# A change to a kernel

A Trainium2 kernel in Tile for eight cores. Each change is traced through the code before it is run; then its result is given, and at the end why.

## The inputs

From the reference program:

~~~python
D_MODEL = 1024
BATCH = 1
SEQ = 1024
DEPTH = 1
GRID_W = 64
D_CONV = 512
CONV_WIDTH = 31
N_HEADS = 8
HEAD_DIM = 64
D_ATTN = N_HEADS * HEAD_DIM
WIN_H_MAX = 8
WIN_W = 16
N_EXPERTS = 64
TOP_K = 8
N_GROUPS = 8
TOPK_GROUPS = 4
D_EXPERT = 256
D_SHARED = 256
ROUTE_SCALE = 2.5
DISPATCH_BLOCK = 128
EPS = 1e-6
SPLITS = (D_CONV, 2 * D_CONV, 2 * D_CONV + D_ATTN, 2 * D_CONV + 2 * D_ATTN,
          2 * D_CONV + 3 * D_ATTN, 2 * D_CONV + 3 * D_ATTN + D_MODEL)
D_IN = 2 * D_CONV + 3 * D_ATTN + 2 * D_MODEL
kernel_name = 'hybrid_conformer_natten_moe_block'
_drawn_inputs = setup_float32
def setup_float32(seed: int = 0) -> dict:
    key = jax.random.key(0)
    ks = jax.random.split(key, 24)
    L = DEPTH
    f32 = jnp.float32
    def nrm(k, shape, scale):
        return jax.random.normal(k, shape, f32) * scale
    return {
        'x': nrm(ks[0], (BATCH, SEQ, D_MODEL), 1.0),
        'norm_mix_g': 1.0 + nrm(ks[1], (L, D_MODEL), 0.02),
        'w_in': nrm(ks[2], (L, D_MODEL, D_IN), D_MODEL ** -0.5),
        'q_norm_g': 1.0 + nrm(ks[3], (L, HEAD_DIM), 0.02),
        'k_norm_g': 1.0 + nrm(ks[4], (L, HEAD_DIM), 0.02),
        'rpb': nrm(ks[5], (L, N_HEADS, 2 * WIN_H_MAX - 1, 2 * WIN_W - 1), 0.5),
        'conv_dw_w': nrm(ks[6], (L, CONV_WIDTH, 1, D_CONV), CONV_WIDTH ** -0.5),
        'conv_dw_b': nrm(ks[7], (L, D_CONV), 0.02),
        'conv_ln_g': 1.0 + nrm(ks[8], (L, D_CONV), 0.02),
        'conv_ln_b': nrm(ks[9], (L, D_CONV), 0.02),
        'w_conv_out': nrm(ks[10], (L, D_CONV, D_MODEL), D_CONV ** -0.5),
        'w_attn_out': nrm(ks[11], (L, D_ATTN, D_MODEL), D_ATTN ** -0.5),
        'w_o': nrm(ks[12], (L, D_MODEL, D_MODEL), D_MODEL ** -0.5),
        'norm_ffn_g': 1.0 + nrm(ks[13], (L, D_MODEL), 0.02),
        'w_router': nrm(ks[14], (L, D_MODEL, N_EXPERTS), D_MODEL ** -0.5),
        'router_bias': nrm(ks[15], (L, N_EXPERTS), 0.01),
        'w_exp_gate': nrm(ks[16], (L, N_EXPERTS, D_MODEL, D_EXPERT), D_MODEL ** -0.5),
        'w_exp_up': nrm(ks[17], (L, N_EXPERTS, D_MODEL, D_EXPERT), D_MODEL ** -0.5),
        'w_exp_down': nrm(ks[18], (L, N_EXPERTS, D_EXPERT, D_MODEL), D_EXPERT ** -0.5),
        'w_sh_gate': nrm(ks[19], (L, D_MODEL, D_SHARED), D_MODEL ** -0.5),
        'w_sh_up': nrm(ks[20], (L, D_MODEL, D_SHARED), D_MODEL ** -0.5),
        'w_sh_down': nrm(ks[21], (L, D_SHARED, D_MODEL), D_SHARED ** -0.5),
    }
def setup_float32(seed=0):
    import zlib
    import numpy as np
    out = dict(_drawn_inputs(seed))
    spreads = {}
    factors = {'q_norm_g': 2.783, 'k_norm_g': 2.877}
    for name, (base, spread) in spreads.items():
        noise = np.random.default_rng([zlib.crc32(name.encode()), seed]).standard_normal(out[name].shape)
        drawn = base * np.exp(spread * noise) if base else spread * noise
        out[name] = __import__('jax').numpy.asarray(drawn.astype(out[name].dtype))
    for name, factor in factors.items():
        out[name] = (out[name] * factor).astype(out[name].dtype)
    return out
def setup_inputs():
    return {k: jnp.asarray(v).astype(jnp.bfloat16) for k, v in setup_float32(0).items()}
~~~

## The kernel

This version passes the check below. Parts that the changes do not touch are left out, as marked.

~~~python
import numpy as np
import ml_dtypes
from concourse import bass, mybir
from concourse.replica_groups import get_cc_xor_peer_info
BF = mybir.dt.bfloat16
F16 = mybir.dt.float16
F32 = mybir.dt.float32
ALU = mybir.AluOpType
ACTF = mybir.ActivationFunctionType
AX = mybir.AxisListType
EPS = 1e-6
BIG = 1e30
C8 = ("core_a", "core_b", "hbm")
GROUP = [list(range(8))]
CAP = 32
FULL = CAP
LAST = 4
def input_shard_spec():
    return {
        "x": (None, C8, None),
        "rpb": (None, C8, None, None),
        "conv_dw_w": (None, None, None, C8),
        "conv_dw_b": (None, C8),
    }
def kernel(tc, ins, outs):
# ... lines 26 to 29 left out
    V, A, G = nc.vector, nc.scalar, nc.gpsimd
    def after(inst, earlier):
        tc.add_manual_dep(inst.ins, earlier.ins.name,
                          mybir.DependencyInfo(mybir.DependencyClass.Sync, mybir.DependencyReason.DATA), reason="order")
    flow = []
    DEPTH = 3
    def bulk(out, in_):
        i = ld(out=out, in_=in_)
        if len(flow) >= DEPTH:
            after(i, flow[-DEPTH])
        flow.append(i)
        return i
    def bulk_rows(dst, src, step=128):
        k = src.shape[0] // 128
        q = step // 128
        v = src.rearrange("(k p) f -> p k f", p=128)
        for i in range(0, k, q):
            bulk(dst[:, i:i + q], v[:, i:i + q])
    def hold(trigger):
        flow.extend([trigger] * DEPTH)
    def exchange(dst, src, stream, behind=None, **pat):
        with tc.collective(replica_groups=GROUP, shared_outs=[dst], sems=1, stream=stream) as cc:
            inc = cc.remote_dma_broadcast_einops(dst, src, remote_sem=cc.sems[0], **pat)
            trigger = cc.last_trigger
            if behind is not None:
                tc.add_manual_dep(trigger.ins, behind.ins.name,
                                  mybir.DependencyInfo(mybir.DependencyClass.NoSync, mybir.DependencyReason.DATA), reason="order")
            cc.wait_inc(cc.sems[0], inc, acquire=[dst])
            return trigger
    def gather(moves, own):
        sems = [(tc.alloc_semaphore(f"arrived{q}", fresh=True), tc.alloc_semaphore(f"sent{q}", fresh=True)) for q, _, _, _ in moves]
        def engines(peer):
            return bin(peer.peer_dma_mask).count("1")
        def peer_of(logical, rank, arm):
            return get_cc_xor_peer_info(logical, rank, node_id_4=arm.node_id_4)
# ... lines 65 to 82 left out
    with tc.sbuf_pool(name="persist", bufs=1) as pp:
# ... lines 84 to 86 left out
        def b1(shape, dt, name, slot=None):
            if slot is None:
                slot = order[turn[0] % len(order)]
                turn[0] += 1
            return ps.tile(shape, dt, name=name, tag=f"s{slot}", bufs=1)
        def b2(shape, dt, name):
            return ps.tile(shape, dt, name=name, tag="b2", bufs=2)
        lnd = pp.tile([128, 1], F32, name="lnd")
        xo = pp.tile([128, 1024], BF, name="xo")
        ld(out=xo[:], in_=ins["x"][0])
        gm1 = pp.tile([1, 1024], BF, name="gm1")
        expo = pp.tile([128, 8], F32, name="expo")
# ... lines 99 to 101 left out
        def const(arr, dt, name):
            t = pp.tile(list(arr.shape), dt, name=name)
            src = nc.inline_tensor(arr, name=name + "_c")
            lda(out=t[:], in_=src[:, :])
            return t
# ... lines 107 to 110 left out
        c16 = const(np.concatenate([np.eye(128), np.tile(np.eye(32), (4, 1)), np.triu(np.ones((128, 128)), 1), shift,
                                    np.tile(np.arange(1, CAP + 1), (128, 1)), 2 * np.eye(128)], 1).astype(f16np), F16, "c16")
# ... lines 113 to 115 left out
        rpd = nc.dram_tensor("rpd", [17, 160], BF)
# ... lines 117 to 120 left out
        ones = pp.tile([128, 128], F16, name="ones")
        G.memset(ones[:], 1.0)
        wca = pp.tile([128, 8, 1024], BF, name="wca")
        wcv, wat = wca[:, 0:4], wca[:, 4:8]
        wo = pp.tile([128, 8, 1024], BF, name="wo")
        wsg = pp.tile([128, 8, 512], BF, name="wsg")
        wsd = pp.tile([128, 2, 1024], BF, name="wsd")
        wrt = pp.tile([128, 8, 64], BF, name="wrt")
        NPRE = 5
        weg = [pp.tile([128, 8, 512], BF, name=f"weg{e}") for e in range(NPRE)]
        wed = [pp.tile([128, 2, 1024], BF, name=f"wed{e}") for e in range(NPRE)]
        lnr = pp.tile([128, 2, 512], F16, name="lnr")
        gfb = pp.tile([128, 1024], BF, name="gfb")
        rbb = pp.tile([128, 64], BF, name="rbb")
        ctr = pp.tile([128, 8, 64], F16, name="ctr")
        atr = pp.tile([128, 8, 64], F16, name="atr")
        gr = pp.tile([128, 8, 256], F16, name="gr")
        z = pp.tile([128, 512], F16, name="z")
        zt = pp.tile([128, 512], F16, name="zt")
        zs = pp.tile([128, 512], F16, name="zs")
        cat = pp.tile([128, 8, 128], F16, name="cat")
        lnst = pp.tile([128, 16], F32, name="lnst")
        gh = pp.tile([128, 8], F32, name="gh")
        whl = lnr[:].rearrange("p i (k e) -> p i k e", e=64)
        with tc.manual_schedule(engines={mybir.EngineType.PE, mybir.EngineType.DVE, mybir.EngineType.Activation}):
            with tc.sbuf_pool(name="p1", bufs=1) as p1:
                wi = p1.tile([128, 8, 576], BF, name="wi")
                win = ins["w_in"][0].rearrange("(k p) f -> p k f", p=128)
                def wcols(parts):
                    return [ld(out=wi[:, :, off:off + width], in_=win[:, :, bass.ds(pid * width + base, width)])
                            for off, base, width in parts]
                wcols(((0, 1024, 64), (64, 1536, 64), (128, 2048, 64)))
                dwz = p1.tile([124, 2, 4, 32], BF, name="dwz")
# ... lines 154 to 163 left out
                braw = p1.tile([128, 14, 64], BF, name="braw")
                junk = p1.tile([128, 512], F16, name="junk")
                junkv = p1.tile([128, 512], BF, name="junkv")
                ss = p1.tile([128, 2], F32, name="ss")
                A.activation(junk[:], xo[:, 0:512], ACTF.Square, scale=1.0 / 32, accum_out=ss[:, 0:1])
                V.tensor_tensor_reduce(out=junkv[:], in0=xo[:, 512:1024], in1=xo[:, 512:1024], scale=1.0 / 1024, scalar=0.0,
                                       op0=ALU.mult, op1=ALU.add, accum_out=ss[:, 1:2])
                rs = p1.tile([128, 1], F32, name="rs")
                V.tensor_scalar(rs[:], ss[:, 0:1], ss[:, 1:2], EPS, op0=ALU.add, op1=ALU.add)
                G.tensor_tensor(out=rs[:], in0=rs[:], in1=expo[:, 0:1], op=ALU.pow)
                gmb = b2([128, 2, 512], F32, "gmb")
                for i in range(2):
                    mm(gmb[:, i], lhsT=ones[0:1, :], rhs=gm1[:, i * 512:(i + 1) * 512], start=True, stop=True)
                hts, htos, hxs = [], [], []
                for i in range(2):
                    hx = p1.tile([128, 512], F16, name=f"hx{i}")
# ... lines 180 to 184 left out
                    hto = p1.tile([128, 512], F16, name=f"hto{i}")
                    A.copy(hto[:], hps[:].rearrange("p k t -> p (k t)"))
                    htos.append(hto)
                    hts.append(p1.tile([128, 8, 4, 128], F16, name=f"ht{i}"))
# ... lines 189 to 199 left out
                def hcol(k, lo, hi):
                    return hts[k // 4][:, lo:hi, k % 4, :]
# ... lines 202 to 210 left out
                qg = p1.tile([64, 2], BF, name="qg")
                ld(out=qg[:, 0:1], in_=ins["q_norm_g"][0].unsqueeze(1))
                ld(out=qg[:, 1:2], in_=ins["k_norm_g"][0].unsqueeze(1))
                dwb0 = p1.tile([128, 2], BF, name="dwb0")
                for i in range(4):
                    ld(out=dwb0[i * 32:(i + 1) * 32, :], in_=ins["conv_dw_b"][0].rearrange("(g c) -> c g", g=2))
                qgf = p1.tile([64, 1], F32, name="qgf")
                dwb = p1.tile([128, 2], F32, name="dwb")
                def warm(n, ptile):
                    for _ in range(n):
                        mm(ptile[:, 0:512], lhsT=id16, rhs=xo[:, 0:512], start=True, stop=True)
# ... lines 222 to 228 left out
                lnb = p1.tile([128, 2, 512], BF, name="lnb")
# ... lines 230 to 237 left out
                def expert_loads(g, d, first):
                    loads = []
                    for dst, name in ((g[:, :, 0:256], "w_exp_gate"), (g[:, :, 256:512], "w_exp_up")):
                        src = ins[name][0].rearrange("e (k p) f -> p e k f", p=128)
                        for k in (0, 4):
                            loads.append((dst[:, k:k + 4], src[:, bass.ds(first, 1), k:k + 4].rearrange("p e k f -> p (e k) f")))
                    src = ins["w_exp_down"][0].rearrange("e (k p) f -> p e k f", p=128)
                    for k in range(2):
                        loads.append((d[:, k:k + 1], src[:, bass.ds(first, 1), k:k + 1].rearrange("p e k f -> p (e k) f")))
                    return loads
                def load_expert(e):
                    for dst, src in expert_loads(weg[e], wed[e], pid * 8 + e):
                        bulk(dst, src)
                qkf = p1.tile([128, 8, 128], F32, name="qkf")
                qn = p1.tile([128, 8, 128], F16, name="qn")
                vt = p1.tile([128, 8, 64], F16, name="vt")
                qT = p1.tile([64, 1024], F16, name="qT")
                kT = p1.tile([64, 1024], F16, name="kT")
                qss = p1.tile([128, 16], F32, name="qss")
                qrs = p1.tile([128, 16], F32, name="qrs")
                wtab = p1.tile([128, 2, 36], F16, name="wtab")
                diag = p1.tile([128, 72, 32], F16, name="diag")
# ... lines 260 to 262 left out
                def proj_qk(i, ks):
                    for t in range(i * 4, i * 4 + 4):
                        for k in ks:
                            mm(qk[i][:, t % 4 * 2:t % 4 * 2 + 2, :].rearrange("p a b -> p (a b)"), lhsT=hcol(k, t, t + 1), rhs=wi[:, k, 0:128],
                               start=(k == 0 and t % 4 == 0), stop=(k == 7 and t % 4 == 3), skip_group_check=True)
                def proj_v(ks):
                    for t in range(8):
                        for k in ks:
                            mm(vps[:, t, :], lhsT=hcol(k, t, t + 1), rhs=wi[:, k, 128:192],
                               start=(k == 0 and t == 0), stop=(k == 7 and t == 7), skip_group_check=True)
                def make_diag(g):
                    V.tensor_tensor(out=diag[:, g * 36:g * 36 + 36], in0=i32.unsqueeze(1).to_broadcast([128, 36, 32]),
                                    in1=wtab[:, g].unsqueeze(2).to_broadcast([128, 36, 32]), op=ALU.mult)
# ... lines 276 to 286 left out
                u = p1.tile([128, 2, 264], F16, name="u")
                V.memset(u[:, :, 0:4], 0.0)
                V.memset(u[:, :, 260:264], 0.0)
                uu = p1.tile([64, 1024], F16, name="uu")
                bt = p1.tile([128, 14, 64], BF, name="bt")
                bi = p1.tile([128, 9, 64], BF, name="bi")
                def square_qk(i):
                    A.activation(qkf[:, i * 4:i * 4 + 4, :].rearrange("p a b -> p (a b)"), qk[i][:].rearrange("p a b -> p (a b)"),
                                 ACTF.Square, scale=0.125)
                def rms_qk(i):
                    s8 = slice(i * 8, i * 8 + 8)
                    V.tensor_reduce(out=qss[:, s8], in_=qkf[:, i * 4:i * 4 + 4, :].rearrange("p a (b d) -> p (a b) d", d=64),
                                    axis=AX.X, op=ALU.add)
                    V.tensor_scalar(qss[:, s8], qss[:, s8], EPS, None, op0=ALU.add)
                    G.tensor_tensor(out=qrs[:, s8], in0=qss[:, s8], in1=expo[:, 0:8], op=ALU.pow)
                def norm_qk(i):
                    V.tensor_tensor(out=qn[:, i * 4:i * 4 + 4, :].rearrange("p a (b d) -> p (a b) d", d=64), in0=qk[i][:],
                                    in1=qrs[:, i * 8:i * 8 + 8].unsqueeze(2).to_broadcast([128, 8, 64]), op=ALU.mult)
                def transpose_qk(i):
                    tps = b1([128, 4, 128], F16, "tps", 3)
                    for t in range(4):
                        nc.tensor.transpose(tps[:, t, :], qn[:, i * 4 + t, :], id16)
                    cl = slice(i * 512, i * 512 + 512)
                    A.activation(qT[:, cl], tps[0:64].rearrange("p a b -> p (a b)"), ACTF.Copy, scale=qgf[:])
                    V.tensor_copy(kT[:, cl], tps[64:128].rearrange("p a b -> p (a b)"))
                aps = {}
                def proj_conv(h, ks):
                    if h not in aps:
                        aps[h] = b1([128, 512], F32, f"aps{h}", 1 + h)
                    for k in ks:
                        mm(aps[h][:], lhsT=wi[:, k, 192:320], rhs=hcol(k, h * 4, h * 4 + 4), start=k == 0, stop=k == 7)
                ths = {}
                def gate_conv(h):
                    ths[h] = p1.tile([64, 512], F16, name="th", bufs=2)
                    A.activation(ths[h][:], aps[h][64:128], ACTF.Tanh, scale=0.5)
                def gated(h):
                    V.scalar_tensor_tensor(out=uu[:, h * 512:(h + 1) * 512], in0=ths[h][:], scalar=1.0, in1=aps[h][0:64],
                                           op0=ALU.add, op1=ALU.mult)
                def phases(g):
                    for p in range(4):
                        V.tensor_copy(u[p * 32:(p + 1) * 32, g, 4:260], uu[g * 32:g * 32 + 32, bass.ds(p, 256, step=4)])
                def conv(g):
                    for j in range(9):
                        mm(cps[:, g * 256:(g + 1) * 256], lhsT=diag[:, g * 36 + j * 4:g * 36 + j * 4 + 4, :].rearrange("p q c -> p (q c)"),
                           rhs=u[:, g, j:j + 256], start=(g == 0 and j == 0), stop=(g == 1 and j == 8), skip_group_check=True)
# ... lines 332 to 344 left out
                for h in range(2):
                    V.tensor_tensor(out=bt[:, h * 7:h * 7 + 7, :], in0=fps[:, h, 0:448].rearrange("p (a b) -> p a b", a=7),
                                    in1=mask.unsqueeze(1).to_broadcast([128, 7, 64]), op=ALU.add)
                transpose_qk(0)
                norm_qk(1)
# ... lines 350 to 352 left out
                oa = p1.tile([128, 8, 64], F16, name="oa")
                blk = {}
                def rows(b):
                    if b < 2:
                        return 0, 8, bt[:, 6 - 2 * b:14 - 2 * b, :]
                    if b < 6:
                        return 2 * b - 4, 9, bi[:]
                    return 8, 8, bt[:, 14 - 2 * b:22 - 2 * b, :]
                def att_scores(b):
                    r0, nr, bias = rows(b)
                    n = nr * 64
                    sps = b2([128, 1024], F32, "sps")
                    mm(sps[:, 0:512], lhsT=qT[:, b * 128:(b + 1) * 128], rhs=kT[:, r0 * 64:r0 * 64 + 512], start=True, stop=True)
                    if nr == 9:
                        mm(sps[:, 512:576], lhsT=qT[:, b * 128:(b + 1) * 128], rhs=kT[:, r0 * 64 + 512:r0 * 64 + 576], start=True, stop=True)
                    blk[b] = sps
                def att_exp(b):
                    r0, nr, bias = rows(b)
                    n, sps = nr * 64, blk[b]
                    sm = p1.tile([128, 576], F32, name="sm", bufs=2)
                    mn = p1.tile([128, 1], F32, name="mn", bufs=2)
                    V.tensor_tensor_reduce(out=sm[:, 0:n], in0=sps[:, 0:n], in1=bias.rearrange("p a b -> p (a b)"), scale=1.0, scalar=3e38,
                                           op0=ALU.add, op1=ALU.min, accum_out=mn[:])
                    pe = p1.tile([128, 576], F16, name="pe", bufs=3)
                    sume = p1.tile([128, 1], F32, name="sume", bufs=3)
                    A.activation(pe[:, 0:n], sm[:, 0:n], ACTF.Exp, scale=-1.0, bias=mn[:], accum_out=sume[:])
                    blk[b] = (pe, sume)
                def att_transpose(b):
# ... lines 381 to 387 left out
                    pT = p1.tile([128, 5, 128], F16, name="pT", bufs=2)
# ... lines 389 to 391 left out
                    rec = p1.tile([128, 1], F32, name="rec", bufs=2)
                    V.reciprocal(rec[:], sume[:])
                    blk[b] = (pT, rec)
                def att_out(b):
                    r0, nr, _ = rows(b)
                    pT, rec = blk[b]
                    ops = b1([128, 64], F32, "ops")
                    for i in range(4):
                        mm(ops[:], lhsT=pT[:, i, :], rhs=vt[:, r0 // 2 + i, :], start=i == 0, stop=(i == 3 and nr == 8))
                    if nr == 9:
                        mm(ops[:], lhsT=pT[0:64, 4, :], rhs=vt[0:64, r0 // 2 + 4, :], start=False, stop=True)
                    A.activation(oa[:, b, :], ops[:], ACTF.Copy, scale=rec[:])
                gt = p1.tile([128, 8, 2, 128], F16, name="gt")
                gates = [(m, h, k) for m in range(2) for h in range(2) for k in range(8)]
                gtile = {}
                def gate_steps(n):
                    for m, h, k in gates[:n]:
                        if k == 0:
                            gtile[0] = b1([128, 512], F32, "gps", 0)
                        gps = gtile[0]
                        mm(gps[:], lhsT=wi[:, k, 320 + m * 128:448 + m * 128], rhs=hcol(k, h * 4, h * 4 + 4),
                           start=k == 0, stop=k == 7)
                        if k == 7:
                            A.activation(gt[:, h * 4:(h + 1) * 4, m, :], gps[:].rearrange("p (a b) -> p a b", a=4), ACTF.Tanh, scale=0.5)
                    del gates[:n]
                cv = p1.tile([64, 1024], F16, name="cv")
                cvp = p1.tile([128, 2, 256], F16, name="cvp")
                def conv_phases(g):
                    for p in range(4):
                        (G if g == 0 else V).tensor_copy(cv[g * 32:(g + 1) * 32, bass.ds(3 - p, 256, step=4)], cvp[p * 32:(p + 1) * 32, g])
# ... lines 422 to 434 left out
                wg = p1.tile([128, 8, 64], F32, name="wg")
                c2 = ctr[:].rearrange("p r f -> p (r f)")
                for b in range(8):
# ... lines 438 to 444 left out
                        def xT(c, w=1):
                            if c >= 6:
                                return xT3[:, c - 6:c - 6 + w, :]
                            if c >= 4:
                                return xT2[:, c - 4:c - 4 + w, :]
                            return xT1[:, c:c + w, :]
# ... lines 451 to 466 left out
                    else:
                        if b == 5:
                            zf = wg[:].rearrange("p a b -> p (a b)")
                            V.scalar_tensor_tensor(out=zf, in0=c2, scalar=lnst[:, 8:9], in1=lnr[:, 0], op0=ALU.subtract, op1=ALU.mult)
                            V.scalar_tensor_tensor(out=z[:], in0=zf, scalar=lnst[:, 11:12], in1=lnr[:, 1], op0=ALU.mult, op1=ALU.add)
                        gate_steps(8 if b == 5 else 4)
                        if b == 5:
                            A.activation(zt[:], z[:], ACTF.Tanh)
                    if b == 7:
                        gps2 = b1([128, 8], F32, "gps2")
                        for k in range(8):
                            mm(gps2[:, k:k + 1], lhsT=gfb[0:1, k * 128:(k + 1) * 128], rhs=ones[0:1, 0:1], start=k == 0, stop=k == 7,
                               skip_group_check=True)
                        for i in range(2):
# ... lines 481 to 492 left out
                    if b == 2:
# ... lines 494 to 496 left out
                        ct = p1.tile([128, 8, 64], F16, name="ct")
                        V.tensor_copy(ct[:], ctp[:])
                        exchange(ctr[:], ct[:], "A", rearrange="R p S f -> S p R f")
                    if b == 4:
                        V.tensor_scalar(lnr[:], lnb[:], 0.5, None, op0=ALU.mult)
                        V.bn_stats(lnst[:, 0:6], c2)
                        V.bn_aggr(lnst[:, 8:10], lnst[:, 0:6])
                        V.tensor_scalar(lnst[:, 10:11], lnst[:, 9:10], EPS, None, op0=ALU.add)
                        lnp = G.tensor_tensor(out=lnst[:, 11:12], in0=lnst[:, 10:11], in1=expo[:, 0:1], op=ALU.pow)
                    if b == 6:
                        for i in range(2):
                            part = slice(i * 256, i * 256 + 256)
                            V.scalar_tensor_tensor(out=zs[:, part], in0=zt[:, part], scalar=1.0, in1=z[:, part], op0=ALU.add, op1=ALU.mult)
                    if b == 5:
                        exchange(gr[:], gt[:].rearrange("p s m t -> p s (m t)"), "C", behind=lnp, rearrange="R p S f -> S p R f")
# ... lines 512 to 516 left out
            with tc.sbuf_pool(name="p2", bufs=1, reuse_waits="tile") as p2:
                weg.append(p2.tile([128, 8, 512], BF, name="weg5"))
                wed.append(p2.tile([128, 2, 1024], BF, name="wed5"))
# ... lines 520 to 523 left out
                for hf in range(2):
                    if hf == 1:
# ... lines 526 to 528 left out
                            nc.tensor.transpose(p5[:, k, :], a2[:, k * 128:(k + 1) * 128], id16)
                        A.copy(cat[:, 4:8, :], p5[:])
                        mT = p2.tile([128, 8, 128], F16, name="mT")
                    yc = b1([128, 4, 128], F32, "yc")
                    for k in range(4):
                        for j in range(4):
                            c0 = (hf * 4 + j) * 128
                            mm(yc[:, j, :], lhsT=wcv[:, k, c0:c0 + 128], rhs=cat[:, k, :], start=k == 0 and j == 0, stop=k == 3,
                               skip_group_check=True)
                    ycs.append(yc)
                t1s = []
                for hf in range(2):
                    t1 = p2.tile([128, 4, 128], F16, name=f"t1{hf}")
                    V.scalar_tensor_tensor(out=t1[:], in0=gr[:, hf * 4:hf * 4 + 4, 0:128], scalar=1.0, in1=ycs[hf][:], op0=ALU.add, op1=ALU.mult)
                    t1s.append(t1)
                for hf in range(2):
                    ya = b1([128, 4, 128], F32, "ya")
                    for j in range(4):
                        c0 = (hf * 4 + j) * 128
                        for k in range(4):
                            mm(ya[:, j, :], lhsT=wat[:, k, c0:c0 + 128], rhs=cat[:, 4 + k, :], start=k == 0, stop=k == 3)
                    t2 = p2.tile([128, 4, 128], F16, name="t2", bufs=2)
                    V.scalar_tensor_tensor(out=t2[:], in0=gr[:, hf * 4:hf * 4 + 4, 128:256], scalar=1.0, in1=ya[:], op0=ALU.add, op1=ALU.mult)
                    V.tensor_tensor(out=mT[:, hf * 4:hf * 4 + 4, :], in0=t1s[hf][:], in1=t2[:], op=ALU.add)
                i64f = p2.tile([128, 64], F32, name="i64f")
                G.iota(i64f[:], pattern=[[1, 64]], base=0, channel_multiplier=0, allow_small_or_imprecise_dtypes=True)
                rbh = p2.tile([128, 64], F32, name="rbh")
                V.tensor_scalar(rbh[:], rbb[:], 0.5, None, op0=ALU.add)
                x2 = p2.tile([128, 1024], F32, name="x2")
                h2 = p2.tile([128, 1024], BF, name="h2")
                x2T = cat
                x2L = gr[:, :, 0:128]
                h2T = p2.tile([128, 8, 128], F16, name="h2T")
                sq = p2.tile([128, 8, 128], BF, name="sq")
                lps = b1([128, 64], F32, "lps")
                ssp = b1([128, 1], F32, "ssp")
                def mix(cs, js):
                    for j in js:
                        for c in cs:
                            mm(xT(c)[:, 0], lhsT=wo[:, j, c * 128:(c + 1) * 128], rhs=mT[:, j, :], start=False, stop=j == 7,
                               skip_group_check=True)
                def piece(cs):
                    c = slice(cs[0], cs[-1] + 1)
                    A.activation(sq[:, c, :], xT(cs[0], len(cs)), ACTF.Square, scale=0.5)
                    V.tensor_scalar(x2T[:, c, :], xT(cs[0], len(cs)), 0.5, None, op0=ALU.mult)
                def low_piece(cs):
                    c = slice(cs[0], cs[-1] + 1)
                    V.scalar_tensor_tensor(out=x2L[:, c, :], in0=xT(cs[0], len(cs)), scalar=0.5, in1=x2T[:, c, :], op0=ALU.mult, op1=ALU.subtract)
                def logits(cs):
                    for c in cs:
                        mm(ssp[:], lhsT=sq[:, c, :], rhs=ones[:, 0:1], start=c == 0, stop=c == 7, skip_group_check=True)
                    if cs[-1] == 7:
                        token_rows(1)
                    for c in cs:
                        for i in range(2):
                            mm(lps[:], lhsT=x2T[:, c, :], rhs=whl[:, i, c, :], start=c == 0 and i == 0, stop=False, skip_group_check=True)
                xps = [b2([128, 512], F32, f"xps{n}") for n in range(2)]
                rows2 = [(n, j) for n in range(2) for j in range(-1, 8)]
                def token_rows(count):
                    for n, j in rows2[:count]:
                        hs = slice(n * 512, (n + 1) * 512)
                        mm(xps[n][:], lhsT=twoI if j < 0 else mT[:, j, :], rhs=xo[:, hs] if j < 0 else wo[:, j, hs], start=j < 0, stop=j == 7)
                        if j == 7 and n == 0:
                            A.activation(x2[:, hs], xps[n][:], ACTF.Copy, scale=0.5)
                    del rows2[:count]
                mix(range(4), range(4))
                mix(range(4), range(4, 8))
                piece(range(4))
                mix(range(4, 6), range(8))
                piece(range(4, 6))
                low_piece(range(4))
                mix(range(6, 8), range(8))
                piece(range(6, 8))
                logits(range(4))
                logits(range(4, 6))
                token_rows(1)
                logits(range(6, 8))
                token_rows(1)
                s1 = p2.tile([128, 1], F32, name="s1")
                V.tensor_scalar(s1[:], ssp[:], 1.0 / 1024, EPS, op0=ALU.mult, op1=ALU.add)
                r2 = p2.tile([128, 1], F32, name="r2")
                low_piece(range(4, 6))
                low_piece(range(6, 8))
                for c in range(8):
                    mm(lps[:], lhsT=x2L[:, c, :], rhs=whl[:, 0, c, :], start=False, stop=c == 7, skip_group_check=True)
                pw = G.tensor_tensor(out=r2[:], in0=s1[:], in1=expo[:, 0:1], op=ALU.pow)
                r2h = p2.tile([128, 1], F32, name="r2h")
                ph = G.tensor_scalar(r2h[:], r2[:], 0.5, None, op0=ALU.mult)
                sc = p2.tile([128, 64], F32, name="sc")
                A.activation(sc[:], lps[:], ACTF.Tanh, scale=r2[:])
                hg = G.tensor_tensor(out=h2T[:], in0=x2T[:], in1=gh[:].unsqueeze(2).to_broadcast([128, 8, 128]), op=ALU.mult)
                tc.add_manual_dep(hg.ins, ph.ins.name,
                                  mybir.DependencyInfo(mybir.DependencyClass.NoSync, mybir.DependencyReason.DATA), reason="order")
                A.activation(x2[:, 512:1024], gfb[:, 0:512], ACTF.Copy, scale=r2[:])
                token_rows(12)
                G.tensor_tensor(out=h2[:, 0:512], in0=x2[:, 0:512], in1=x2[:, 512:1024], op=ALU.mult)
                wsum = p2.tile([128, 1], F32, name="wsum")
                wt = p2.tile([128, 64], F32, name="wt")
                wt16 = p2.tile([128, 64], F16, name="wt16")
                hr2 = p2.tile([128, 1], F32, name="hr2")
                bs = p2.tile([128, 64], F32, name="bs")
                V.scalar_tensor_tensor(out=bs[:], in0=sc[:], scalar=0.5, in1=rbh[:], op0=ALU.mult, op1=ALU.add)
                m8 = p2.tile([128, 8, 8], F32, name="m8")
                for g in range(8):
                    V.max(out=m8[:, g, :], in_=bs[:, g * 8:(g + 1) * 8])
                gs = p2.tile([128, 8], F32, name="gs")
                V.tensor_tensor(out=gs[:], in0=m8[:, :, 0], in1=m8[:, :, 1], op=ALU.add)
                V.tensor_scalar(sc[:], sc[:], 0.5, 0.5, op0=ALU.mult, op1=ALU.add)
                V.scalar_tensor_tensor(out=hr2[:], in0=r2[:], scalar=2.0, in1=r2[:], op0=ALU.mult, op1=ALU.mult)
                g8 = p2.tile([128, 8], F32, name="g8")
                V.max(out=g8[:], in_=gs[:])
                V.tensor_scalar(gs[:], gs[:], g8[:, 3:4], -BIG, op0=ALU.is_lt, op1=ALU.mult)
                V.tensor_tensor(out=bs[:].rearrange("p (g e) -> p g e", g=8), in0=bs[:].rearrange("p (g e) -> p g e", g=8),
                                in1=gs[:].unsqueeze(2).to_broadcast([128, 8, 8]), op=ALU.add)
                V.max(out=g8[:], in_=bs[:])
                sel = p2.tile([128, 64], F16, name="sel")
                V.tensor_scalar(sel[:], bs[:], g8[:, 7:8], None, op0=ALU.is_ge)
                V.scalar_tensor_tensor(out=wt[:], in0=sel[:], scalar=1.0, in1=sc[:], op0=ALU.mult, op1=ALU.mult, accum_out=wsum[:])
                V.reciprocal(wsum[:], wsum[:])
                V.tensor_scalar(wt16[:], wt[:], wsum[:], 1.25, op0=ALU.mult, op1=ALU.mult)
                pos = b1([128, 2, 64], F32, "pos")
                mm(pos[:, 0], lhsT=tri, rhs=sel[:], start=True, stop=True)
                mm(pos[:, 1], lhsT=ones[:], rhs=sel[:], start=True, stop=True)
                cnt = p2.tile([128, 64], F32, name="cnt")
                A.copy(cnt[:], pos[:, 1])
                token_rows(8)
                pm1 = p2.tile([128, 64], F16, name="pm1")
                V.scalar_tensor_tensor(out=pm1[:], in0=pos[:, 0], scalar=1.0, in1=sel[:], op0=ALU.add, op1=ALU.mult)
                psa_pool.__exit__(None, None, None)
                psb_pool = tc.psum_pool(name="psb", bufs=1, reuse_waits="tile")
                ps2 = psb_pool.__enter__()
                def bm(shape, dt, name):
                    return ps2.tile(shape, dt, name=name, tag="m", bufs=4)
                acc = [ps2.tile([128, 512], F32, name=f"acc{n}") for n in range(2)]
                gp, up = (ps2.tile([128, 2, 256], F32, name=n) for n in ("gp", "up"))
                xrs = [p2.tile([128, 8, 8, CAP], BF, name=f"xr{i}")[:] for i in range(2)]
                xrs.append(wca[:, 6:8].rearrange("p a f -> p (a f)").rearrange("p (r k a) -> p r k a", r=8, k=8))
                yrs = [p2.tile([128, 2, 1024], F16, name=f"yr{i}")[:] for i in range(2)]
                yrs.append(gr[:].rearrange("p r f -> p (r f)").rearrange("p (b f) -> p b f", b=2))
                pm3 = pm1[:].rearrange("p (s e) -> p s e", s=8)
                state, ohs = {}, {}
                def onehot(e):
                    oh = p2.tile([128, 8, CAP], BF, name="oh", bufs=3)
                    V.tensor_tensor(out=oh[:], in0=iot.unsqueeze(1).to_broadcast([128, 8, CAP]),
                                    in1=pm3[:, :, e:e + 1].to_broadcast([128, 8, CAP]), op=ALU.is_equal)
                    ohs[e] = oh
                def dispatch(e, odd=0, also=None):
                    oh = ohs[e]
                    xs = p2.tile([128, 8, 8, CAP], BF, name="xs", bufs=2)
                    for k2 in range(4):
                        xp = bm([128, 2, 256], F32, "xp")
                        for i in range(2):
                            k = k2 * 2 + i
                            mm(xp[:, i, :], lhsT=h2[:, k * 128:(k + 1) * 128], rhs=oh[:].rearrange("p s a -> p (s a)"), start=True, stop=True)
                        dst = xs[:, :, k2 * 2:k2 * 2 + 2, :].rearrange("p s k a -> p k s a")
                        src = xp[:].rearrange("p k (s a) -> p k s a", s=8)
                        if k2 % 2 == odd:
                            A.copy(dst, src)
                        else:
                            V.tensor_copy(dst, src)
                        if also is not None and k2 == 0:
                            also()
                    xr = xrs[e % 3]
                    t = exchange(xr.rearrange("p r k a -> p r (k a)"), xs[:].rearrange("p s k a -> p s (k a)"), "A",
                                 rearrange="R p S f -> S p R f")
                    state[e] = [xr]
                    return t
                def weigh(e):
                    woh = p2.tile([128, 8, CAP], F16, name="woh", bufs=2)
                    V.tensor_tensor(out=woh[:], in0=ohs[e][:], in1=wt3[:, :, e:e + 1].to_broadcast([128, 8, CAP]), op=ALU.mult)
                    ohs[e] = woh
                def weigh_t(e):
                    wps2 = bm([128, 2, 128], F16, "wps2")
                    for b in range(2):
                        nc.tensor.transpose(wps2[:, b, :], ohs[e][:].rearrange("p s (a b) -> p b (s a)", b=2)[:, b, :], id16)
                    woT = p2.tile([128, 2, 128], F16, name="woT", bufs=4)
                    A.copy(woT[:], wps2[:])
                    state[e].append(woT)
                def shapes(e):
                    return [nc.tensor.shape_register(4 + (e % 2) * 2 + i) for i in range(2)]
                def set_shapes(e):
                    ne = nc.tensor.value_load(most[0:1, e:e + 1], min_val=1, max_val=CAP)
                    nc.tensor.move_shape(shapes(e), [[(1, ne), (8 * CAP, 8)], [(1, ne), (CAP, 8)]])
                def expert_up(e):
                    xr = state[e][0]
                    rin, rout = shapes(e)
                    for t, c in ((gp, 0), (up, 256)):
                        for f in range(2):
                            o = t[:, f, :].rearrange("p (s a) -> p s a", a=CAP).shape_from_register(rout)
                            for k in range(8):
                                mm(o, lhsT=weg[e][:, k, c + f * 128:c + (f + 1) * 128], rhs=xr[:, :, k, :].shape_from_register(rin),
                                   start=k == 0, stop=k == 7)
                    th = p2.tile([128, 2, 256], F16, name="eth", bufs=2)
                    A.activation(th[:], gp[:], ACTF.Tanh, scale=0.5)
                    sg = p2.tile([128, 2, 256], F32, name="esg", bufs=2)
                    V.scalar_tensor_tensor(out=sg[:], in0=th[:], scalar=1.0, in1=gp[:], op0=ALU.add, op1=ALU.mult)
                    ac = p2.tile([128, 2, 8, CAP], F16, name="eac", bufs=4)
                    V.tensor_tensor(out=ac[:].rearrange("p f s a -> p f (s a)"), in0=sg[:], in1=up[:], op=ALU.mult)
                    state[e].append(ac)
                def expert_down(e, behind):
                    ac = state[e][1]
                    av = ac[:].rearrange("p f s (a b) -> p f b (s a)", b=2)
                    y = p2.tile([128, 2, 1024], F16, name="y", bufs=2)
                    yr = yrs[e % 3]
                    for b in range(2):
                        for n in range(2):
                            yp = bm([128, 512], F32, "yp")
                            for f in range(2):
                                mm(yp[:], lhsT=av[:, f, b, :], rhs=wed[e][:, f, n * 512:(n + 1) * 512], start=f == 0, stop=f == 1)
                            if n == 0:
                                A.copy(y[:, b, 0:512], yp[:])
                            else:
                                V.tensor_copy(y[:, b, 512:1024], yp[:])
                    exchange(yr, y[:], "B", behind, rearrange="R (S a) b f -> S (R a) b f")
                    state[e].append(yr)
                def combine(e):
                    woT, yr = state[e][2], state[e][3]
                    for n in range(2):
                        for b in range(2):
                            mm(acc[n][:], lhsT=woT[:, b, :], rhs=yr[:, b, n * 512:(n + 1) * 512], start=False, stop=False,
                               skip_group_check=True)
                cov = p2.tile([128, 64], F32, name="cov")
                over = p2.tile([128, 1], F32, name="over")
                overi = p2.tile([128, 1], mybir.dt.int32, name="overi")
                V.scalar_tensor_tensor(out=cov[:], in0=pos[:, 1], scalar=float(FULL), in1=ones[:, 0:64], op0=ALU.is_gt, op1=ALU.mult, accum_out=over[:])
                onehot(0)
                V.tensor_copy(overi[:, 0:1], over[:])
                V.scalar_tensor_tensor(out=h2[:, 512:1024], in0=xps[1][:], scalar=r2h[:], in1=gfb[:, 512:1024], op0=ALU.mult, op1=ALU.mult)
                cntr = p2.tile([128, 8, 8], F32, name="cntr")
                exchange(cntr[:], cnt[:].rearrange("p (s e) -> p s e", s=8), "C", rearrange="R p S f -> S p R f")
                most = p2.tile([128, 8], mybir.dt.int32, name="most")
                A.activation(x2[:, 512:1024], xps[1][:], ACTF.Copy, scale=0.5)
                mostf = p2.tile([128, 8], F32, name="mostf")
                def counts():
                    V.tensor_reduce(mostf[:], cntr[:].rearrange("p r e -> p e r"), axis=AX.X, op=ALU.max)
                    V.tensor_scalar(most[:], mostf[:], 1.0, float(CAP), op0=ALU.max, op1=ALU.min)
                first = dispatch(0, 1, counts)
                for t in (gp, up):
                    A.activation(t[:].rearrange("p a b -> p (a b)"), xo[:, 0:512], ACTF.Copy, scale=0.0)
                onehot(1)
                sgu = bm([128, 512], F32, "sgu")
                for k in range(8):
                    mm(sgu[:], lhsT=h2T[:, k, :], rhs=wsg[:, k, :], start=k == 0, stop=k == 7)
                wt3 = wt16[:].rearrange("p (s e) -> p s e", s=8)
                set_shapes(0)
                sth = p2.tile([128, 256], F16, name="sth")
                sg = p2.tile([128, 256], F32, name="sg")
                sact = p2.tile([128, 256], F16, name="sact")
                sT = p2.tile([128, 2, 128], F16, name="sT")
                flag = nc.values_load(overi[0:1, 0:1], min_val=0, max_val=64)
                with tc.If(flag > 0):
                    wov = p2.tile([128, 64], F32, name="wov")
                    V.scalar_tensor_tensor(out=wov[:], in0=pm1[:], scalar=float(FULL), in1=wt16[:], op0=ALU.is_gt, op1=ALU.mult)
                    jo = p2.tile([128, 64], F32, name="jo")
                    mx = p2.tile([128, 8], F32, name="mx")
                    ix = p2.tile([128, 8], mybir.dt.uint32, name="ix")
                    ixf = p2.tile([128, 1], F32, name="ixf")
                    wcol = p2.tile([128, 1], F32, name="wcol")
                    with tc.For_i(0, flag, 1):
                        V.max(out=mx[:], in_=cov[:])
                        V.max_index(out=ix[:], in_max=mx[:], in_values=cov[:])
                        V.tensor_copy(ixf[:], ix[:, 0:1])
                        V.tensor_scalar(jo[:], i64f[:], ixf[:], None, op0=ALU.is_equal)
                        which = nc.sync.value_load(ix[0:1, 0:1], min_val=0, max_val=63)
                        og, od_ = weg[3], wed[3]
                        for dst, src in expert_loads(og, od_, which):
                            ld(out=dst, in_=src)
                        V.scalar_tensor_tensor(out=cov[:], in0=jo[:], scalar=0.5, in1=cov[:], op0=ALU.is_lt, op1=ALU.mult)
                        V.scalar_tensor_tensor(out=jo[:], in0=jo[:], scalar=2.0, in1=wov[:], op0=ALU.mult, op1=ALU.mult, accum_out=wcol[:])
                        ogu = gp[:].rearrange("p a b -> p (a b)")
                        for k in range(8):
                            mm(ogu, lhsT=h2T[:, k, :], rhs=og[:, k, :], start=k == 0, stop=k == 7)
                        A.activation(sth[:], ogu[:, 0:256], ACTF.Tanh, scale=r2[:])
                        V.scalar_tensor_tensor(out=sg[:], in0=sth[:], scalar=1.0, in1=ogu[:, 0:256], op0=ALU.add, op1=ALU.mult)
                        V.scalar_tensor_tensor(out=sact[:], in0=sg[:], scalar=hr2[:], in1=ogu[:, 256:512], op0=ALU.mult, op1=ALU.mult)
                        otp = bm([128, 2, 128], F16, "otp")
                        for f in range(2):
                            nc.tensor.transpose(otp[:, f, :], sact[:, f * 128:(f + 1) * 128], id16)
                        V.tensor_copy(sT[:], otp[:])
                        for n in range(2):
                            oy = bm([128, 512], F32, "oy")
                            for f in range(2):
                                mm(oy[:], lhsT=sT[:, f, :], rhs=od_[:, f, n * 512:(n + 1) * 512], start=f == 0, stop=f == 1)
                            hs = slice(n * 512, (n + 1) * 512)
                            V.scalar_tensor_tensor(out=x2[:, hs], in0=oy[:], scalar=wcol[:], in1=x2[:, hs], op0=ALU.mult, op1=ALU.add)
                dispatch(1)
                onehot(2)
                hold(first)
                for e in range(3, 8):
                    load_expert(e)
                A.activation(sth[:], sgu[:, 0:256], ACTF.Tanh, scale=r2[:])
                V.scalar_tensor_tensor(out=sg[:], in0=sth[:], scalar=1.0, in1=sgu[:, 0:256], op0=ALU.add, op1=ALU.mult)
                V.scalar_tensor_tensor(out=sact[:], in0=sg[:], scalar=hr2[:], in1=sgu[:, 256:512], op0=ALU.mult, op1=ALU.mult)
                weigh(0)
                for e in range(LAST):
                    expert_up(e)
                    set_shapes(e + 1)
                    if e == 0:
                        stp = bm([128, 2, 128], F16, "stp")
                        for f in range(2):
                            nc.tensor.transpose(stp[:, f, :], sact[:, f * 128:(f + 1) * 128], id16)
                        V.tensor_copy(sT[:], stp[:])
                    trig = dispatch(e + 2)
                    if e == 0:
                        for f in range(2):
                            for n in range(2):
                                mm(acc[n][:], lhsT=sT[:, f, :], rhs=wsd[:, f, n * 512:(n + 1) * 512], start=f == 0, stop=False,
                                   skip_group_check=True)
                    weigh_t(e)
                    if e >= 2:
                        combine(e - 2)
                    expert_down(e, trig)
                    weigh(e + 1)
                    if e + 3 < 8:
                        onehot(e + 3)
                fin = range(LAST, 8)
                for e in fin:
                    expert_up(e)
                    if e < 7:
                        set_shapes(e + 1)
                    if e + 2 < 8:
                        dispatch(e + 2)
                    if e < 7:
                        weigh(e + 1)
                    if e + 3 < 8:
                        onehot(e + 3)
                    weigh_t(e)
                    if e < LAST + 2:
                        combine(e - 2)
                ne = len(fin)
                ylast, yrlast, outp = [], [], []
                for q in range(4):
                    o = (q % 2) * ne * 512
                    ylast.append(weg[1 + q // 2][:].rearrange("p a f -> p (a f)")[:, o:o + ne * 512].rearrange("p (g f) -> p g f", f=256))
                    yrlast.append(weg[3 + q // 2][:].rearrange("p a f -> p (a f)")[:, o:o + ne * 512].rearrange("p (g f) -> p g f", f=256))
                    outp.append(gfb[:, q * 256:(q + 1) * 256])
                def down_piece(q, part=range(ne)):
                    for i in part:
                        e = fin[i]
                        av = state[e][1][:].rearrange("p f s (a b) -> p f b (s a)", b=2)
                        yp = bm([128, 2, 256], F32, "yl")
                        for b in range(2):
                            for f in range(2):
                                mm(yp[:, b, :], lhsT=av[:, f, b, :], rhs=wed[e][:, f, q * 256:(q + 1) * 256], start=f == 0, stop=f == 1)
                        if (q * ne + i) % 2 == 0:
                            A.copy(ylast[q][:, i * 2:i * 2 + 2], yp[:])
                        else:
                            V.tensor_copy(ylast[q][:, i * 2:i * 2 + 2], yp[:])
                    if part[-1] == ne - 1:
                        exchange(yrlast[q], ylast[q], "ABDE"[q], rearrange="R (S a) g f -> S (R a) g f")
                def combine_piece(q):
                    n, lo = q // 2, (q % 2) * 256
                    for i, e in enumerate(fin):
                        for b in range(2):
                            mm(acc[n][:, lo:lo + 256], lhsT=state[e][2][:, b, :], rhs=yrlast[q][:, i * 2 + b, :], start=False,
                               stop=e == 7 and b == 1, skip_group_check=True)
                    V.tensor_tensor(out=outp[q], in0=acc[n][:, lo:lo + 256], in1=x2[:, q * 256:(q + 1) * 256], op=ALU.add)
                od = outs[0][0].rearrange("(r p) f -> p r f", p=128)
                late = [wsd, wed[0], wed[1], wsg]
                def place(q):
                    return late[q][:].rearrange("p a f -> p (a f)")[:, 0:2048].rearrange("p (r f) -> p r f", r=8)
                def send_out(*qs):
                    gather([(q, place(q), outp[q], late[q]) for q in qs], gfb)
                    for q in qs:
                        ld(out=od[:, 0, q * 256:(q + 1) * 256], in_=outp[q])
                        ld(out=od[:, 1:8, q * 256:(q + 1) * 256], in_=place(q)[:, 1:8])
# ... lines 895 to 906 left out
~~~

## The check

Each version is built for the chip and then run in the instruction-level simulator with its race detector on. The run must end, and the outputs must be finite and agree with the reference within bounds. A version can fail by a data race, a semaphore race, a deadlock, NaN or inf, wrong values, a read of memory that it has not written, or a refusal by the build. The simulator fills memory that was never written with NaN and refuses most reads of bytes that still belong to an earlier tile. Tile gives a tile its slot at its first write; tiles of one tag take their slots in the order in which the code first writes them, while other ready work may be reordered; a deadlock over slots is found when the kernel is built. The race detector takes semaphore waits and drains, with what follows from them, as order. Queue order serves between TensorE's matmuls and transposes, except in the row-tile case below; on another engine it does not order a compute instruction's write after an earlier compute instruction's read, whatever the distance. It also counts as data races, when nothing orders them, two engines on one PSUM bank and 32-partition quadrant, reads included; two matmuls from different row tiles of one tiling mode into one bank and quadrant; and two Pool instructions in which different Q7 cores both read or both write the same 16 partitions, the cores being counted from each operand's start partition. A wait on an engine's compute instruction covers its earlier compute instructions. Most reads of SBUF or PSUM bytes last written under another tensor's name are refused, padding included.

## Change 1, to the kernel above

~~~diff
--- before.py
+++ after.py
@@ -644,16 +644,14 @@
                 sel = p2.tile([128, 64], F16, name="sel")
                 V.tensor_scalar(sel[:], bs[:], g8[:, 7:8], None, op0=ALU.is_ge)
                 V.scalar_tensor_tensor(out=wt[:], in0=sel[:], scalar=1.0, in1=sc[:], op0=ALU.mult, op1=ALU.mult, accum_out=wsum[:])
-                V.reciprocal(wsum[:], wsum[:])
-                V.tensor_scalar(wt16[:], wt[:], wsum[:], 1.25, op0=ALU.mult, op1=ALU.mult)
                 pos = b1([128, 2, 64], F32, "pos")
                 mm(pos[:, 0], lhsT=tri, rhs=sel[:], start=True, stop=True)
                 mm(pos[:, 1], lhsT=ones[:], rhs=sel[:], start=True, stop=True)
+                pm1 = p2.tile([128, 64], F16, name="pm1")
+                V.scalar_tensor_tensor(out=pm1[:], in0=pos[:, 0], scalar=1.0, in1=sel[:], op0=ALU.add, op1=ALU.mult)
                 cnt = p2.tile([128, 64], F32, name="cnt")
                 A.copy(cnt[:], pos[:, 1])
                 token_rows(8)
-                pm1 = p2.tile([128, 64], F16, name="pm1")
-                V.scalar_tensor_tensor(out=pm1[:], in0=pos[:, 0], scalar=1.0, in1=sel[:], op0=ALU.add, op1=ALU.mult)
                 psa_pool.__exit__(None, None, None)
                 psb_pool = tc.psum_pool(name="psb", bufs=1, reuse_waits="tile")
                 ps2 = psb_pool.__enter__()
@@ -750,9 +748,7 @@
                 cov = p2.tile([128, 64], F32, name="cov")
                 over = p2.tile([128, 1], F32, name="over")
                 overi = p2.tile([128, 1], mybir.dt.int32, name="overi")
-                V.scalar_tensor_tensor(out=cov[:], in0=pos[:, 1], scalar=float(FULL), in1=ones[:, 0:64], op0=ALU.is_gt, op1=ALU.mult, accum_out=over[:])
                 onehot(0)
-                V.tensor_copy(overi[:, 0:1], over[:])
                 V.scalar_tensor_tensor(out=h2[:, 512:1024], in0=xps[1][:], scalar=r2h[:], in1=gfb[:, 512:1024], op0=ALU.mult, op1=ALU.mult)
                 cntr = p2.tile([128, 8, 8], F32, name="cntr")
                 exchange(cntr[:], cnt[:].rearrange("p (s e) -> p s e", s=8), "C", rearrange="R p S f -> S p R f")
@@ -762,10 +758,14 @@
                 def counts():
                     V.tensor_reduce(mostf[:], cntr[:].rearrange("p r e -> p e r"), axis=AX.X, op=ALU.max)
                     V.tensor_scalar(most[:], mostf[:], 1.0, float(CAP), op0=ALU.max, op1=ALU.min)
+                    V.scalar_tensor_tensor(out=cov[:], in0=pos[:, 1], scalar=float(FULL), in1=ones[:, 0:64], op0=ALU.is_gt, op1=ALU.mult, accum_out=over[:])
+                    V.tensor_copy(overi[:, 0:1], over[:])
                 first = dispatch(0, 1, counts)
                 for t in (gp, up):
                     A.activation(t[:].rearrange("p a b -> p (a b)"), xo[:, 0:512], ACTF.Copy, scale=0.0)
                 onehot(1)
+                V.reciprocal(wsum[:], wsum[:])
+                V.tensor_scalar(wt16[:], wt[:], wsum[:], 1.25, op0=ALU.mult, op1=ALU.mult)
                 sgu = bm([128, 512], F32, "sgu")
                 for k in range(8):
                     mm(sgu[:], lhsT=h2T[:, k, :], rhs=wsg[:, k, :], start=k == 0, stop=k == 7)
~~~

### Trace

1. The hunks, in order.
 - Hunk 1 takes `V.reciprocal(wsum...)` and the `wt16` scaling out from before `pos`. It moves `pm1` (reads `pos[:, 0]`) ahead of `A.copy(cnt[:], pos[:, 1])` and `token_rows(8)`.
 - Hunk 2 removes the write of `cov`/`over` (reads `pos[:, 1]`) and the copy to `overi` from around `onehot(0)`.
 - Hunk 3 puts these two at the end of `counts()`, and puts the reciprocal and `wt16` after `onehot(1)`.
 - Tiles touched are `wsum`, `wt16`, `pm1`, `cov`, `over`, `overi`, `sel` and `wt` in p2, `ones`, and the PSUM tile `pos` of the closed pool. No shape, tag or semaphore is edited.

2. Is anything read before its moved write? `wsum` is written by `accum_out=wsum[:]`, which stays put, and the in-place reciprocal follows it. `wt16` is first read through `wt3`, by `weigh(0)` after the If block, and by `wov` inside it. Both follow `onehot(1)`. `pm1` is read by `onehot(0)`, later than its new place. `overi` is read by `nc.values_load(overi[0:1, 0:1]...)`, and `cov` by `V.max(out=mx[:], in_=cov[:])`. `dispatch(0, 1, counts)` calls `counts` at trip k2=0, before both. Every reader comes after its writer in program order.

3. Does `pm1` collide with the matmuls or with the `cnt` copy in the bank of `pos`? `pos` is 128 x 2 x 64 F32, 512 bytes, so one bank. Both matmuls are issued before `pm1`. The second has `start=True`, which per the Trainium skill clears bits over the bank and not data, so `pos[:, 0]` keeps its values. The Vector read and ScalarE read are accesses to one tile in one bank, and Tile orders such a pair, now with `pm1` first. `token_rows(8)` writes `xps[1]`, another tile. The count remains 1+1+1+12+8 = 23 against 18 rows, the slice simply ending. No race here.

4. Are the moved operands legal? `cov` takes `pos[:, 1]` from PSUM and `ones[:, 0:64]` from SBUF, one PSUM tensor input, which the Trainium skill's PSUM page allows for VectorE. The other moved lines work in SBUF. The instructions are the same as before, and their values depend on unmodified sources: `cov`, `wsum` and `pos` have no intervening writer.

5. Same-engine neighbours: `over` is read by the `tensor_copy` next behind its writer, and `wsum` by the scaling next behind the reciprocal. VectorE does not make such a read safe unaided, but these are ordinary tiles whose read-after-write dependencies Tile tracks and guards with a semaphore.

6. `pos` now lives longer. Could a psb tile wait for it in a circle? DVE, PE and Activation are under `manual_schedule`, so code order holds. On DVE the order is now `onehot(0)`, `h2[:, 512:1024]`, the k2=0 copy of `xp` (0 % 2 differs from odd=1, so Vector), then `counts` with `cov`. If the first `xp` had the bank of `pos`, its matmul would wait for `cov`, `cov` would stand behind the Vector copy of that `xp`, and the build would find a cycle.

7. Which bank holds what? psb has 4 slots of "m", two `acc`, `gp` and `up`: 8 banks. psa has `b2` at two banks twice plus four one-bank tags. `pos` takes `order[turn[0] % len(order)]`; `order` and several `b1` calls are in lines left out, so its slot cannot be formed. The cycle needs `pos` under exactly the first "m" slot. Under the second slot, the k2=1 matmul waits for `cov`, which needs only `pos`, the k2=0 copy and the counts exchange, so it proceeds. The third and fourth slots go the same way. `gp` and `up` are first written by Activation after `dispatch(0)`, and `acc` later still. The printed lines do not establish the one bad placement.

8. Does `cov` behind the `cntr` reduce hang across cores? `counts` waits for exchange "C", whose source is `cnt`, written by the Activation copy well before. No core needs `flag` to send it. Already `set_shapes(0)` needed `most` from the same exchange before the If. The flag merely arrives later, after dispatch 0, on every core alike.

9. Removed blocks: early `cov` depended on the `pos` matmuls. The `pm1` write still waits on those matmuls and precedes `onehot(0)`. The reciprocal's wait on `wsum` travels with it.

10. Weighing: data order, values and operands hold. The riskiest access is the late read of `pos[:, 1]` in `counts()`. `reuse_waits="tile"` keeps a new PSUM tile from overtaking it, and a circle arises only if the k2=0 `xp` shares its bank, which nothing printed shows. The forecast is a pass, with a build-time deadlock as the remaining risk.

Verdict before the run: it passes the check (chance of passing: 73 in 100).

### Result

The version deadlocked.

~~~text
concourse.bass_interp.DeadlockException: Deadlock detected!
Core 0, ins I-1107, BassTilePoolBoundary (release boundary of pool psa) from kernel.py::655 deadlocked waiting for instruction I-1140, InstTensorScalarPtr from kernel.py::761 to complete in instruction I-1107
Core 0, ins I-1107, BassTilePoolBoundary (release boundary of pool psa) from kernel.py::655 deadlocked waiting for instruction I-3996, BassTileRelease from test.py::544 to start in instruction I-1107
Core 0, ins I-1108, BassTilePoolBoundary (alloc boundary of pool psb) from kernel.py::657 deadlocked waiting for instruction I-1107, BassTilePoolBoundary (release boundary of pool psa) from kernel.py::655 to start in instruction I-1108
Core 0, ins I-1135, InstMatmult from kernel.py::680 deadlocked waiting for instruction I-1108, BassTilePoolBoundary (alloc boundary of pool psb) from kernel.py::657 to complete in instruction I-1135
Core 0, ins I-1136, InstMatmult from kernel.py::680 deadlocked waiting for instruction I-1108, BassTilePoolBoundary (alloc boundary of pool psb) from kernel.py::657 to complete in instruction I-1136
Core 0, ins I-1136, InstMatmult from kernel.py::680 deadlocked waiting for instruction I-1135, InstMatmult from kernel.py::680 to start in instruction I-1136
Core 0, ins I-1137, InstTensorCopy from kernel.py::686 deadlocked waiting for instruction I-1135, InstMatmult from kernel.py::680 to complete in instruction I-1137
Core 0, ins I-1137, InstTensorCopy from kernel.py::686 deadlocked waiting for instruction I-1108, BassTilePoolBoundary (alloc boundary of pool psb) from kernel.py::657 to complete in instruction I-1137
Core 0, ins I-1137, InstTensorCopy from kernel.py::686 deadlocked waiting fo
~~~

## Trying a fix

The release boundary of pool psa (I-1107, line 655) waits for I-1140, the `cov` instruction at line 761, and for a release, I-3996. The psb alloc boundary I-1108 (line 657) waits for I-1107, and the first `xp` matmuls (I-1135, I-1136, line 680) wait for I-1108. The k2 = 0 Vector copy I-1137 (line 686) waits for them; the message is cut there. Hunk 3 put `cov`, a reader of `pos[:, 1]`, into `counts()`, behind that copy on the code-ordered Vector queue. This closes the circle whatever bank `pos` has. A repair must leave no psa access behind the first psb use on that queue. `cnt` already holds `pos[:, 1]` as F32 in SBUF, so reading it keeps both moved lines where the change wants them; hoisting `cov` would undo part of it. The other printed psa readers, `pm1`, `cnt` and both `xps[1]` reads, precede `dispatch(0)`.

~~~diff
--- before.py
+++ after.py
@@ -759,5 +759,5 @@
                     V.tensor_reduce(mostf[:], cntr[:].rearrange("p r e -> p e r"), axis=AX.X, op=ALU.max)
                     V.tensor_scalar(most[:], mostf[:], 1.0, float(CAP), op0=ALU.max, op1=ALU.min)
-                    V.scalar_tensor_tensor(out=cov[:], in0=pos[:, 1], scalar=float(FULL), in1=ones[:, 0:64], op0=ALU.is_gt, op1=ALU.mult, accum_out=over[:])
+                    V.scalar_tensor_tensor(out=cov[:], in0=cnt[:], scalar=float(FULL), in1=ones[:, 0:64], op0=ALU.is_gt, op1=ALU.mult, accum_out=over[:])
                     V.tensor_copy(overi[:, 0:1], over[:])
                 first = dispatch(0, 1, counts)
~~~

The last psa readers become `pm1`, `cnt` and the two `xps[1]` reads, all ahead of the first psb copy, so both boundaries can pass. `cnt` is [128, 64] F32, has no later writer and is only read by the exchange, so `cov` and `over` keep their values. Both SBUF inputs start at partition 0. What remains is a second fault behind the deadlock, in the later `overi` or `wt16`; their readers still follow them, so this weighs little. Chance of passing: 91 in 100.

The patched version passed the check.

The run confirms that reading `cnt` instead of `pos[:, 1]` removes the deadlock and that the values agree; nothing was run on a chip. The patch cures the fault for the check and gives up no part of the change. "The other printed psa readers" is incomplete: readers of `ssp`, `lps` and `xps[0]`, among others, exist too, and they also precede `dispatch(0)`.

## Why change 1 failed

The deciding rule comes from the message: psb opens only after psa's release boundary, which here waits for the late reader `cov`, and `reuse_waits="tile"` did not remove that wait. The last link, `cov` behind the k2=0 copy, lies past the cut in the message; it follows from the code order that `manual_schedule` keeps on the Vector queue. Before the change the read of `pos[:, 1]` was protected by its place: `cov` read `pos[:, 1]` ahead of `onehot(0)`, before anything on the Vector queue depended on psb.

On a chip. The build stops while the instructions are being ordered, so no program exists and nothing reaches a chip.

The trace in hindsight. Step 6 found the right chain, from `cov` behind the k2=0 copy to the `xp` matmul behind `pos`. It then added an unchecked condition: the circle closes only if `xp` takes the bank of `pos`. Step 7 spent its effort on that placement, let the second to fourth slots proceed, and dropped the suspicion because `order` could not be formed. Step 10 repeated the condition as a fact. The message shows waits between pool boundaries, so no bank number was needed.

The printed code showed the exposure: `psa_pool.__exit__` comes before `psb_pool.__enter__()`, and in the earlier version every printed access to `pos` and `xps` was issued before the first `xp` matmul. The change made `cov` the one exception, on a manually ordered engine. Step 9 listed moved waits but did not record the loss of that position.

Step 8 tested `cov` against the exchange, which does not appear in the printed part of the message. Step 4 has a false sentence, without effect here: "The other moved lines work in SBUF" overlooks the moved `pm1`, which reads `pos[:, 0]` from PSUM. Its other tensor input `sel` is in SBUF, so it too has only one PSUM input. Steps 2 and 3 hold where they matter: each moved write still precedes its readers, and 23 rows are requested against 18.

To carry over. When an access to a closed pool's tile is moved on a manually scheduled engine, check that it is still issued before any instruction of that engine that depends, directly or through another engine, on any tile of the pool that opens behind the closed pool's release boundary. Per this message, `reuse_waits="tile"` is no reason to make the danger depend on which bank the two tiles share.
